# A change to a kernel

A Trainium2 kernel in raw Bass. Each change is traced through the code before it is run; then its result is given, and at the end why.

## The inputs

From the reference program:

~~~python
D_MODEL = 2048
BATCH = 1
SEQ = 512
DEPTH = 1
CTX_LEN = 256
GRID_W = 64
D_MIX = D_MODEL
D_GDN = D_MIX // 2
D_RWKV = D_MIX - D_GDN
GDN_HEAD = 128
GDN_HEADS = D_GDN // GDN_HEAD
RWKV_HEAD = 64
RWKV_HEADS = D_RWKV // RWKV_HEAD
CONV_K = 5
CHUNK = 64
LORA_W = 96
LORA_A = 96
EPS = 1e-6
GN_EPS = 64e-5
GDN_COLS = 4 * D_GDN + 4 * GDN_HEADS
RWKV_SHIFT_COLS = 3 * D_RWKV + 2 * LORA_W + 2 * LORA_A
RWKV_COLS = RWKV_SHIFT_COLS + D_RWKV
IN_COLS = GDN_COLS + RWKV_COLS
_first_inputs = first_inputs
_narrow_inputs = first_inputs
D_MIX_2 = D_MODEL
HEAD_DIM = 64
D_ATTN = D_MIX_2 // 2
D_CONV = D_MIX_2 - D_ATTN
N_Q_HEADS = D_ATTN // HEAD_DIM
N_KV_HEADS = 4
GQA_GROUP = N_Q_HEADS // N_KV_HEADS
D_KV = N_KV_HEADS * HEAD_DIM
WINDOW = 128
BLOCK = 128
CONV_WIDTH = 31
CONV_GROUPS = D_CONV // HEAD_DIM
N_BUCKETS = 32
MAX_DISTANCE = 128
LN_EPS = 1e-5
ALPHA = (2.0 * DEPTH) ** 0.25
BETA = (8.0 * DEPTH) ** -0.25
D_IN = sum(SPLIT_SIZES)
_first_inputs_2 = second_inputs
def setup_inputs(seed=0):
    out = dict(first_inputs(seed))
    for name, value in second_inputs(seed + 1).items():
        if name != "x":
            out[name + "_2"] = value
    return out
def setup_inputs(seed=0):
    import zlib
    import numpy as np
    out = dict(_drawn_inputs(seed))
    spreads = {}
    factors = {'sinks_2': 2.88, 'conv_b_2': 8.0}
    for name, (base, spread) in spreads.items():
        noise = np.random.default_rng([zlib.crc32(name.encode()), seed]).standard_normal(out[name].shape)
        drawn = base * np.exp(spread * noise) if base else spread * noise
        out[name] = jnp.asarray(drawn.astype(out[name].dtype))
    for name, factor in factors.items():
        out[name] = (out[name] * factor).astype(out[name].dtype)
    return out
~~~

## The kernel

This version passes the check below. Parts that the changes do not touch are left out, as marked.

~~~python
import math
from contextlib import ExitStack
import concourse.bass as bass
from concourse import mybir
F32 = mybir.dt.float32
F32R = mybir.dt.float32r
ALU = mybir.AluOpType
ACT = mybir.ActivationFunctionType
AX_X = mybir.AxisListType.X
P = 128
D = 2048
KT = D // P
LAT, CTX = 512, 256
TOK = LAT + CTX
GH = 8
PAIRS = 8
# ... lines 17 to 20 left out
UN = 6
# ... lines 22 to 37 left out
def program(nc, io, out):
    ctx = ExitStack()
    with ctx:
        def sb(name, shape, dtype=F32, scope=ctx):
            return scope.enter_context(nc.sbuf_tensor(name, shape, dtype))
        def pb(name, shape):
            return ctx.enter_context(nc.psum_tensor(name, shape, F32))
        def sem(name):
            return ctx.enter_context(nc.semaphore(name))
# ... lines 47 to 49 left out
        gate = sb("gate", [P, KT])
        gc = sb("gc", [P, GH, 6, UN])
        RP = sb("RP", [P, PAIRS, R_NPAR])
        mod2 = sb("mod2", [P, 48])
        csk = sb("csk", [P, 3 * KT])
# ... lines 55 to 57 left out
        first, work = ctx.enter_context(ExitStack()), ctx.enter_context(ExitStack())
        hT = mixers.enter_context(nc.sbuf_tensor("hT", [P, KT, TOK], F32, side="right"))
        ring = sb("ring", [P, RING, HK, P], scope=first)
        arena = sb("arena", [P, io["arena"]], scope=first)
# ... lines 62 to 66 left out
        C = io["cst_at"]
        ident = cst[:, C["ident"]:C["ident"] + P]
        ones = cst[:, C["ones"]:C["ones"] + P]
# ... lines 70 to 77 left out
        def pr(name, n=1, k=0):
            return par[:, Q[name] + k:Q[name] + k + n]
        gate_rows = nc.dram_tensor("gate_rows", [3, 2, GH, GT], F32, kind="Internal").ap()
# ... lines 81 to 83 left out
        ydram = nc.dram_tensor("ydram", [16, P, LAT], F32, kind="Internal").ap()
# ... lines 85 to 87 left out
        at = [0]
        def carve(*shape):
            n = 1
            for s in shape:
                n *= s
            v = env["arena"][:, at[0]:at[0] + n]
            at[0] += n
            assert at[0] <= env["arena"].shape[1], at[0]
            if len(shape) == 1:
                return v
            names = "abcd"[:len(shape)]
            return v.rearrange("p (" + " ".join(names) + ") -> p " + " ".join(names),
                               **{k: s for k, s in zip(names[1:], shape[1:])})
        S = {}
# ... lines 102 to 104 left out
        ga_d = nc.dram_tensor("ga_d", [GH, P, 3 * TOK + LAT], F32, kind="Internal").ap()
        gv_d = nc.dram_tensor("gv_d", [GH, P, TOK], F32, kind="Internal").ap()
        gs_d = nc.dram_tensor("gs_d", [GH, P, GS_N], F32, kind="Internal").ap()
        nr_d = nc.dram_tensor("nr_d", [GH, 10, P], F32, kind="Internal").ap()
        rk_d = nc.dram_tensor("rk_d", [PAIRS, 2, 3, P, 2, UN, 64], F32, kind="Internal").ap()
        rx_d = nc.dram_tensor("rx_d", [PAIRS, 2, P, 2, UN, 64], F32, kind="Internal").ap()
        rv_d = nc.dram_tensor("rv_d", [PAIRS, 2, P, 2, UN, 64], F32, kind="Internal").ap()
        re_d = nc.dram_tensor("re_d", [PAIRS, 2, P, 2, UN], F32, kind="Internal").ap()
        rb_d = nc.dram_tensor("rb_d", [PAIRS, P, LAT], F32, kind="Internal").ap()
        rz_d = nc.dram_tensor("rz_d", [PAIRS, P, LAT], F32, kind="Internal").ap()
# ... lines 115 to 122 left out
                env["arena"] = sb("arena_b", [P, GATES], scope=gates_work)
# ... lines 124 to 129 left out
                env["arena"] = sb("arena_p", [P, WORK], scope=halves_of_h)
            if prefixes == "rg":
                halves_of_h.close()
                env["arena"] = sb("arena_r", [P, CORE], scope=work)
# ... lines 134 to 140 left out
                env["arena"] = sb("arena2", [P, io["arena"] - KT * LAT - 4 * HK * P])
# ... lines 142 to 147 left out
def phase_mod(nc, e):
    io, hT, par, cst, gate, mod2, carve, pr = (e[k] for k in ("io", "hT", "par", "cst", "gate", "mod2", "carve", "pr"))
    S, pj, xu, tp8, ones, ident, rows = (e[k] for k in ("S", "pj", "xu", "tp8", "ones", "ident", "rows"))
# ... lines 151 to 272 left out
            dve.tensor_tensor(mod[:], modc[:, 0:32, 0:2], pr("b_ada", 64).rearrange("p (n s) -> p n s", s=2), ALU.add).then_inc(S["a_d"], 1)
# ... lines 274 to 285 left out
def phase_gates(nc, e):
    io, hT, carve, S, pj, rows = (e[k] for k in ("io", "hT", "carve", "S", "pj", "rows"))
# ... lines 288 to 307 left out
    with nc.Block() as block:
# ... lines 309 to 356 left out
        def _(dve):
# ... lines 358 to 383 left out
            for d in range(2):
                first = 15 if d else 0
# ... lines 386 to 428 left out
def delta_core(nc, e, free):
    io, S, xu, tp, pjl, pjc, ident, ones, lmask, incl, pr = (
# ... lines 431 to 437 left out
        at, view = [0], free[name]
        def carve(*shape):
            n = 1
            for s in shape:
                n *= s
            at[0] += n
            assert at[0] <= view.shape[1], (name, at[0], view.shape[1])
            return shaped(view[:, at[0] - n:at[0]], *shape) if len(shape) > 1 else view[:, at[0] - n:at[0]]
        return carve
    soon, carve, last = carver("soon"), carver("then"), carver("last")
    A = soon(3 * TOK + LAT)
    k_a, KB, q_a = A[:, 0:TOK], shaped(A[:, TOK:3 * TOK], 2, TOK), A[:, 3 * TOK:3 * TOK + LAT]
    G = shaped(free["G"], 2, TOK)
    ET = shaped(free["ET"], 2, UN, P)
# ... lines 452 to 455 left out
    T = carve(2, UN, P)
# ... lines 457 to 459 left out
    KL = [carve(2, UN, P) for _ in range(2)]
# ... lines 461 to 471 left out
    gate, mod2, acc = e["gate"], e["mod2"], e["arena"][:, CORE - 16 * 512:].rearrange("p (g c) -> p g c", c=512)
    shares = pjc[:, 0:64]
    NT, NX = 8, 6
    def size(l):
        return 8 << l
    def delta_sync(sp):
        def load_a(a):
            if a:
                sp.wait_ge(S["g_mt"], a)
                sp.wait_ge(S["g_d"], a)
            sp.dma_start(A, ga_d[a]).then_inc(S["g_la"], 16)
            for d in range(2):
                sp.dma_start(G[:, d, 0:LAT], gate_rows[0, d, a, 0:LAT].partition_broadcast(P)).then_inc(S["g_lg"], 16)
                sp.dma_start(G[:, d, LAT:TOK], gate_rows[0, d, a, GC:GT].partition_broadcast(P)).then_inc(S["g_lg"], 16)
# ... lines 486 to 531 left out
    def delta_tensor(pe):
# ... lines 533 to 590 left out
        def scan(m):
# ... lines 592 to 594 left out
            for j in range(UN):
# ... lines 596 to 603 left out
                for d in range(2):
                    u = G_ORDER[d][j]
                    if j == 0:
                        pe.wait_ge(S["g_tt"], m * NT + NT - 1 + d)
# ... lines 608 to 616 left out
                if j >= 2:
                    if j > 2:
                        pe.wait_ge(S["g_o"], m * 8 + 2 * (j - 2))
                    elif m:
# ... lines 621 to 627 left out
        def rest(heads_out):
            for n in range(18):
                start(1, n)
# ... lines 631 to 644 stand in the diff
        def start(a, n):
            if n == 0:
                act.wait_ge(S["g_d"], a + 1)
                act.activation(ET[:], ET[:], ACT.Relu, scale=-1.0).then_inc(S["g_e"], 1)
                act.wait_ge(S["g_e"], 2 * a + 1)
                act.activation(ET[:], ET[:], ACT.Exp, scale=-1.0)
                act.activation(tail[a % 3][:], tail[a % 3][:], ACT.Exp).then_inc(S["g_e"], 1)
        def invert(b, n):
            if n in G_TURN:
                l = G_TURN.index(n)
                s = size(l)
                for d in range(2):
                    act.wait_ge(S["g_tr"], b * NT + l * 2 + d + 1)
                    o, i = (halves(TT[b % 2][:, d], s, 1 - d), halves(tp[:, d], s, 1 - d)) if l else (T[:, d], tp[:, d])
                    act.activation(o, i, ACT.Copy).then_inc(S["g_tt"], 1)
        def norm(m, n):
# ... lines 661 to 663 left out
            elif n == 2:
# ... lines 665 to 697 left out
    def delta_vector(dve):
# ... lines 699 to 738 left out
        def invert(b, n):
# ... lines 740 to 758 left out
            elif n in (G_VALUES, G_KEYS):
                w = n - G_VALUES
                dve.wait_ge(S["g_vk"], 2 * b + w + 1)
                for d in range(2):
                    dst, c = (KL[b % 2][:, d], tail[b % 3][:, d]) if w else (bV[b % 2][:, d], gc[:, b, 2 + d])
# ... lines 764 to 817 left out
        def rest(heads_out):
            dve.memset(eps[:], 1e-6).then_inc(S["g_v0"], 1)
            for n in range(18):
                if n in OUT_DVE:
                    heads_out(OUT_DVE.index(n))
                invert(0, n) if n < 3 else None
                start(1, n)
# ... lines 825 to 837 stand in the diff
def stream(sp, e, src, half, tiles, start=0):
    ring, w_loaded, w_used = e["ring"], e["w_loaded"], e["w_used"]
    with sp.Fori(start, tiles // 2) as i:
# ... lines 841 to 845 left out
def split_weights(pool, e, done, loaded, first, halves_n):
    S, ring, w_loaded, w_used = (e[k] for k in ("S", "ring", "w_loaded", "w_used"))
    hi, lo = e["parts"]
    one = e["ones"][:, 0:1].to_broadcast([P, HK * P])
    with pool.Fori(0, halves_n // RING) as i:
        for s in range(RING):
# ... lines 852 to 854 left out
            pool.wait_ge(S[done], DONE + first + i * RING + s - 1)
            pool.tensor_tensor(h, w, one, ALU.mult).then_inc(S[done + "h"], 1)
            pool.wait_ge(S[done + "h"], first + i * RING + s + 1)
            pool.tensor_tensor(l, w, h.bitcast(F32), ALU.subtract).then_inc(w_used, 1)
def column_tile(pe, e, done, lat, ready, each=None):
    S, high, low, w_used = (e[k] for k in ("S", "high", "low", "w_used"))
    w_high, w_low = e["parts"]
    for hf in range(2):
        pe.wait_ge(w_used, ready + hf)
        wh, wl = w_high[:, hf], w_low[:, hf]
        for k in range(HK):
# ... lines 866 to 869 left out
            ah, al = high[:, kk], low[:, kk]
            pe.matmul(lat, wh[:, c], ah, start=kk == 0, stop=False)
            pe.matmul(lat, wh[:, c], al, start=False, stop=False)
# ... lines 873 to 884 stand in the diff
        eng.dma_start(e["lb_d"][:, g].rearrange("u (i j) -> i u j", j=16),
                      LT[s].rearrange("p d u t -> p (d u) t")[:, :, at:at + 16]).then_inc(S[q + "_h1"], 16)
def blocks_in(sp, e, S, q, a, LBr, LB):
    sp.wait_ge(S[q + "_h1"], 128 * a + 128)
    for d, dst in enumerate((LBr[0:48], LB[64:112])):
        sp.dma_start(dst, e["lb_d"][6 * d:6 * d + 6].rearrange("u g c -> (u g) c")).then_inc(S[q + "_h2"], 16)
# ... lines 891 to 905 left out
def begin_blocks(dve, S, q, a, ZB, first):
    if not first:
# ... lines 908 to 934 left out
def half_tile(pe, e, lat, ctxp, s, hf):
    high, low, wh, wl = (e[k] for k in ("high", "low", "wh", "wl"))
    for k in range(HK):
        kk = hf * HK + k
        for n, (w, a) in enumerate(((wh, high), (wh, low), (wl, high))):
            first, final = kk == 0 and n == 0, kk == KT - 1 and n == 2
# ... lines 941 to 945 left out
    S = e["S"]
# ... lines 947 to 951 left out
    S = e["S"]
# ... lines 953 to 968 left out
def phase_proj(nc, e):
    io, carve, S, pj, xu, tp8, blk, istk, rst, RP, pr = (
        e[k] for k in ("io", "carve", "S", "pj", "xu", "tp8", "blk", "istk", "rst", "RP", "pr"))
    C, cst, unused = (e[k] for k in ("C", "cst", "unused"))
    rk_d, rx_d, rv_d, re_d, rb_d, rz_d = (e[k] for k in ("rk_d", "rx_d", "rv_d", "re_d", "rb_d", "rz_d"))
# ... lines 974 to 1002 left out
    gate_rows, nr_d, ga_d, gv_d, gs_d, ones, ident = (
# ... lines 1004 to 1018 left out
    with nc.Block() as block:
# ... lines 1020 to 1140 left out
                    half_tile(pe, e, lats[b][:, 0:LAT], ctxs[b][:, 0:CTX] if ctx else None, 2 * b + hf, hf).then_inc(S["p_done"], 1)
# ... lines 1142 to 1218 left out
        def _(act):
# ... lines 1220 to 1229 left out
            def scaled(h, j):
                src, dst = raws[j], mixed[j]
# ... lines 1232 to 1406 left out
        def _(dve):
# ... lines 1408 to 1437 left out
                dve.tensor_tensor(sg, cs, sg, ALU.subtract).then_inc(S["p_cs"], 1)
# ... lines 1439 to 1453 left out
                dve.tensor_tensor(gi[:, 0:LAT], r, gi[:, 0:LAT], ALU.mult).then_inc(S["p_x"], 1)
# ... lines 1455 to 1529 left out
                dve.scalar_tensor_tensor(kds, r, prm(i, R_RK), kds, ALU.mult, ALU.mult).then_inc(S["p_rk"], 1)
# ... lines 1531 to 1536 left out
                dve.tensor_tensor(kds, v[:, 0:LAT], up[0][:, 0:LAT], ALU.mult).then_inc(S["p_bv"], 1)
# ... lines 1538 to 1562 left out
            for j in range(4):
                x = (raw_k, raw_v)[j % 2]
                weights(2 * j + 4)
                dve.wait_ge(S["p_ev"], j + 1)
                link(dve.tensor_scalar(lora[part, j], x[part], lc[part, j, 0:1], None, ALU.mult))
                shift(dve, lora[:, j], x, lc[:, j], 6, part)
                shift(dve, lora[:, j], x, lc[:, j], 4, part).then_inc(S["p_mix"], 1)
# ... lines 1570 to 1575 left out
            mixes(0, 1, "p_kr")
            weights(16)
            mixes(0, 2, "p_mv")
# ... lines 1579 to 1583 left out
            dve.wait_ge(S["p_mix"], 4)
            dve.wait_ge(S["p_split"], 2 * TILES)
OUT_DVE, OUT_ACT, OUT_AT = (0, 2, 4, 9), (0, 2, 4, 11), 7
def phase_rwkv(nc, e):
    io, carve, S, pj, xu, tp8, istk, RP = (
        e[k] for k in ("io", "carve", "S", "pj", "xu", "tp8", "istk", "RP"))
    rk_d, rx_d, rv_d, re_d, rb_d, rz_d, ydram, unused = (
# ... lines 1591 to 1600 stand in the diff
    RX, MB, MC = ([carve(2, NL[hh], 64) for hh in range(2)] for _ in range(3))
    eg = [carve(2, UN) for _ in range(2)]
    Xs = carve(2, UN, 32)
    e["at"][0] = max(e["at"][0], at_set + 19800)
    at_out = e["at"][0]
    Oc, osq = carve(8, 64), carve(8, 64)
# ... lines 1607 to 1615 stand in the diff
    incl64, strict64 = (bmask[:, 12 + q * 128:140 + q * 128].rearrange("p (d t) -> p d t", d=2) for q in range(2))
    rp = carve(R_NPAR)
    mean, rstd = carve(8), carve(8)
    eps = carve(1)
    arena = e["arena"]
    free = dict(Z=Z, LBr=LBr, LB=LB, ZBr=ZBr, ZB=ZB, tm=tm, bmask=bmask[:, 0:8], soon=soon, G=G, LT=delta_LT, ET=ET,
                then=arena[:, at_set:at_out], last=arena[:, at_out:at_kept])
    delta_sync, delta_tensor, delta_scalar, delta_vector = delta_core(nc, e, free)
    csk, acc = e["csk"], e["arena"][:, CORE - 16 * 512:].rearrange("p (g c) -> p g c", c=512)
# ... lines 1625 to 1629 left out
    HEADS = (slice(0, 64), slice(64, 128))
    MERGE = 3
    NT, NX = 2 * MERGE, 2 * MERGE - 2
# ... lines 1633 to 1637 left out
    def slot(hh, j, d):
        return r_slots(d, hh).index(chunk(hh, j, d))
    def lmask64(level, d):
        at = 12 + 2 * 2 * 64 + ((level - 4) * 2 + d) * 32
        return bmask[:, at:at + 32]
    def load_set(eng, a, there):
        i, hh = a // 2, a % 2
        eng.dma_start(RX[hh][:].rearrange("p d u t -> p d (u t)"), rx_d[i, hh, :, :, 0:NL[hh]].rearrange("p d u t -> p d (u t)")).then_inc(there, 16)
        eng.dma_start(KX[hh][:].rearrange("p d u t -> p (d u t)"), rk_d[i, hh, 0].rearrange("p d u t -> p (d u t)")).then_inc(there, 16)
        eng.dma_start(V[hh][:].rearrange("p d u t -> p (d u t)"), rv_d[i, hh].rearrange("p d u t -> p (d u t)")).then_inc(there, 16)
        eng.dma_start(eg[hh][:].rearrange("p d u -> p (d u)"), re_d[i, hh].rearrange("p d u -> p (d u)")).then_inc(there, 16)
    def set_there(eng, a):
        if a:
            eng.wait_ge(S["r_lp"], a * SET)
        else:
            eng.wait_ge(S["r_ls"], SET)
# ... lines 1654 to 1657 left out
    with nc.Block() as block:
        @block.gpsimd
        def _(pool):
            for n, name in enumerate(("r_y", "r_st")):
                pool.memset(unused[:, n:n + 1], 0.0).then_inc(S[name], 1)
            def weights(x):
                pool.dma_start(late[:, x % LATE], io["w_ada"][8 + x // 16, :, x % 16]).then_inc(S[f"r_lw{x % LATE}"], 16)
            for x in range(LATE):
                weights(x)
# ... lines 1667 to 1680 stand in the diff
        @block.sync
# ... lines 1682 to 1688 stand in the diff
                sp.wait_ge(S["r_y"], 1 + i)
                sp.dma_start(bv[:], rb_d[i]).then_inc(S["r_lb"], 16)
                sp.dma_start(z[:], rz_d[i]).then_inc(S["r_lb"], 16)
            def blocks_there(a):
                sp.wait_ge(S["r_pa"], a * 2 + 2)
                blocks_out(sp, e, S, "r", a, LT[a % 2], range(4))
                blocks_in(sp, e, S, "r", a, LBr, LB)
            def blocks_back(a):
                inverse_out(sp, e, S, "r", a, ZBr, ZB)
# ... lines 1698 to 1711 stand in the diff
        @block.tensor
        def _(pe):
            delta_start, delta_rest = delta_tensor(pe)
            def done(last, sem):
                for ins in last:
# ... lines 1717 to 1726 stand in the diff
                if name == "BT":
# ... lines 1728 to 1745 stand in the diff
                                          start=True, stop=True) for hs in HEADS]
# ... lines 1747 to 1754 stand in the diff
                        last = [pe.matmul(o[hs, d, u], T[hs, d, u] if l else TT[a % 2][hs, d, u], istk[hs], start=True, stop=True)
                                for hs in HEADS]
# ... lines 1757 to 1766 stand in the diff
                        last = [pe.matmul(o[hs, d, u], LT[a % 2][hs, d, u], T[hs, d, u], start=True, stop=True) for hs in HEADS]
                    done(last, "r_x")
            def right(a, l):
                o = bank(a, f"right{l}")
                for d in range(2):
                    pe.wait_ge(S["r_xs"], a * NX + (l - 1) * 2 + d + 1)
                    for u in range(UN):
# ... lines 1774 to 1786 stand in the diff
                    right(a, R_RIGHT.index(n) + 1)
            def scan(i, hh, fill):
                m = i * 2 + hh
                O = outs[i % 2]
                for j in range(UN):
                    at = [(d, chunk(hh, j, d), slot(hh, j, d)) for d in range(2)]
                    if j == 0:
                        set_there(pe, m)
                        pe.wait_ge(S["r_tt"], m * NT + NT)
                    for d, c, u in at:
                        for hs in HEADS:
                            pe.matmul(W_[hs, d], LC[hh][hs, d, u], V[hh][hs, d, u], start=d == 0, stop=False, skip_group_check=True)
                    pe.wait_ge(S["r_s"], states_by(m, j))
                    for d, c, u in at:
                        last = [pe.matmul(W_[hs, d], KX[hh][hs, d, u], St[hs, d], start=False, stop=True, skip_group_check=True) for hs in HEADS]
                    done(last, "r_w")
                    for d, c, u in at:
                        for hs in HEADS:
                            pe.matmul(DS_[hs, d], CT[hh][hs, d, u], V[hh][hs, d, u], start=d == 0, stop=False, skip_group_check=True)
                    for d, c, u in at:
                        for hs in HEADS:
                            pe.matmul(DS_[hs, d], istk[hs], St[hs, d], start=False, stop=False, skip_group_check=True)
                    for d, c, u in at:
                        if c < 8:
                            begins = hh == 0 and j == 4 and d == 0
                            if begins and i >= 2:
                                pe.wait_ge(S["r_y"], i)
# ... lines 1814 to 1833 left out
            def heads_out(i):
                pe.wait_ge(S["r_yx"], i + 1)
                for c in range(8):
                    last = [pe.matmul(outs[i % 2][hs, c], Oc[hs, c], istk[hs], start=True, stop=True) for hs in HEADS]
                done(last, "r_yt")
            def pair(i, more, first=False):
                def fill0(n):
                    prepare(i * 2 + 1, n)
                    if n == OUT_AT and not first:
# ... lines 1843 to 1850 left out
            products(0)
# ... lines 1852 to 1855 left out
                pair(i, True)
            pair(PAIRS - 1, False)
            delta_rest(lambda: heads_out(PAIRS - 1))
# ... lines 1859 to 1881 stand in the diff
                    for d in range(2):
# ... lines 1883 to 1888 stand in the diff
                    act.wait_ge(S["r_w"], m * 12 + 2 * j + 2)
                    if j:
                        act.wait_ge(S["r_sa"], m * 12 + 2 * j)
                    act.activation(W[:], W_, ACT.Copy, scale=-1.0).then_inc(S["r_wc"], 1)
                    if j == 0 and m + 1 < 2 * PAIRS:
                        load_set(act, m + 1, S["r_lp"])
                    for n in range(3 * j, 3 * j + 3):
                        fill(n)
            def heads_out(i, n):
                if n == 0:
                    act.wait_ge(S["r_oc"], i + 1)
                    act.activation(osq[:].rearrange("p c t -> p (c t)"), Oc[:].rearrange("p c t -> p (c t)"), ACT.Square).then_inc(S["r_sq"], 1)
                elif n == 1:
                    act.wait_ge(S["r_vr"], i + 1)
                    act.activation(rstd[:], rstd[:], ACT.Sqrt, bias=eps[:], scale=1.0 / 64).then_inc(S["r_sd"], 1)
                elif n == 2:
                    act.wait_ge(S["r_lb"], i * 32 + 32)
                    act.activation(zs[:], z[:], ACT.Sigmoid).then_inc(S["r_zs"], 1)
                else:
                    act.wait_ge(S["r_y"], 1 + i + 1)
                    act.dma_start(ydram[i + 8], ybuf[:]).then_inc(S["r_st"], 16)
            def pair(i, more, first=False):
# ... lines 1911 to 1930 left out
        def _(dve):
            delta_start, delta_rest = delta_vector(dve)
            n_ = [0]
            def link(ins):
                n_[0] += 1
                ins.then_inc(S["r_v"], 1)
                dve.wait_ge(S["r_v"], n_[0])
            dve.memset(eps[:], 64e-5).then_inc(S["r_v0"], 1)
            dve.memset(LB, 0.0).then_inc(S["r_v0"], 1)
            dve.wait_ge(S["r_v0"], 2)
            dve.wait_ge(S["r_b16"], 16)
            def group(a, name, n):
                hh, o = a % 2, bank(a, name)
                dve.wait_ge(S["r_q"], a * 6 + 2 * n + 2)
                dst, mask, nu = {"LC": (LC, strict64, UN), "MB": (MB, incl64, NL[hh]), "MC": (MC, incl64, NL[hh])}[name]
                dve.tensor_tensor(dst[hh][:], o[:, :, 0:nu], mask.unsqueeze(2).to_broadcast([P, 2, nu, 64]), ALU.mult).then_inc(S["r_pd"], 1)
            def spread(a):
                dve.wait_ge(S["r_h4"], 64 * a + 64)
                dve.tensor_tensor(TT[a % 2][:].rearrange("p d u (b j) -> p (d u) b j", j=16),
                                  Z[:].rearrange("p d u j -> p (d u) j").unsqueeze(2).to_broadcast([P, 2 * UN, 4, 16]),
                                  bmask[:, 8:12].unsqueeze(1).unsqueeze(3).to_broadcast([P, 2 * UN, 4, 16]), ALU.mult).then_inc(S["r_t"], 2)
            def blocks(a, n):
                if n == R_TURNED:
                    begin_blocks(dve, S, "r", a, ZB, a == 0)
                    blocks_turn(dve, S, "r", a, LBr, LB)
                for k in R_STEPS.get(n, ()):
                    step_blocks(dve, S, "r", a, k, LB, ZB, tm)
# ... lines 1958 to 1968 stand in the diff
                    for d in range(2):
                        dve.wait_ge(S["r_x"], a * 2 * NX + (l - 1) * 4 + 2 * d + 2)
                        mk = lmask64(l + 3, d).rearrange("p (n b) -> p n b", b=b).unsqueeze(1).to_broadcast([P, UN, 32 // b, b])
                        dve.tensor_tensor(Xs[:, d].rearrange("p u (n b) -> p u n b", b=b), halves(o[:, d], b, d), mk, ALU.mult).then_inc(S["r_xs"], 1)
                if n in R_RIGHT:
                    l = R_RIGHT.index(n) + 1
                    b, o = 8 << l, bank(a, f"right{l}")
                    for d in range(2):
                        dve.wait_ge(S["r_u"], a * 2 * NX + (l - 1) * 4 + 2 * d + 2)
                        v = halves(T[:, d], b, d)
                        dve.tensor_tensor(v, v, o[:, d, :, 0:32].rearrange("p u (n b) -> p u n b", b=b), ALU.add).then_inc(S["r_t"], 1)
            def scan(i, hh, fill):
                m = i * 2 + hh
                egs = eg[hh][:].rearrange("p d u -> p (d u)")
                for j in range(UN):
# ... lines 1984 to 1987 left out
                    dve.wait_ge(S["r_sa"], m * 12 + 2 * j + 2)
                    dve.tensor_copy(SA[j % 2][:], SA_).then_inc(S["r_sac"], 1)
                    fill(3 * j + 1)
                    dve.wait_ge(S["r_ds"], m * 12 + 2 * j + 2)
                    dve.tensor_tensor(St[:], DS_, egs[:, u0:u1 + 1:u1 - u0].unsqueeze(2).to_broadcast([P, 2, 64]), ALU.mult).then_inc(S["r_s"], 1)
                    fill(3 * j + 2)
            def heads_out(i, n):
                O, yT = outs[i % 2], outs[i % 2].rearrange("p c t -> p (c t)")
                if n == 0:
                    dve.wait_ge(S["r_o"], outs_by(2 * i + 1))
# ... lines 1998 to 2000 left out
                    dve.tensor_tensor(Oc[:], O, mean.unsqueeze(2).to_broadcast([P, 8, 64]), ALU.subtract).then_inc(S["r_oc"], 1)
                elif n == 1:
                    dve.wait_ge(S["r_sq"], i + 1)
                    dve.tensor_reduce(rstd[:], osq[:], AX_X, ALU.add).then_inc(S["r_vr"], 1)
                elif n == 2:
                    dve.wait_ge(S["r_sd"], i + 1)
                    link(dve.reciprocal(rstd[:], rstd[:]))
                    dve.tensor_tensor(Oc[:], Oc[:], rstd.unsqueeze(2).to_broadcast([P, 8, 64]), ALU.mult).then_inc(S["r_yx"], 1)
                    dve.wait_ge(S["r_zs"], i + 1)
                    link(dve.tensor_tensor(z[:], z[:], zs[:], ALU.mult))
                else:
                    dve.wait_ge(S["r_yt"], 2 * i + 2)
                    link(dve.scalar_tensor_tensor(bv[:], yT, rp[:, R_GG:R_GG + 1], bv[:], ALU.mult, ALU.add))
                    dve.wait_ge(S["r_st"], 1 + i * 16)
                    dve.scalar_tensor_tensor(ybuf[:], bv[:], rp[:, R_GB:R_GB + 1], z[:], ALU.add, ALU.mult).then_inc(S["r_y"], 1)
            def pair(i, more, first=False):
# ... lines 2017 to 2025 stand in the diff
                def fill1(n):
                    if more:
                        prepare(i * 2 + 2, n)
                        blocks(i * 2 + 3, n)
                    else:
                        delta_start(0, n)
                if i:
                    dve.wait_ge(S["r_s"], i * 13)
                dve.memset(St[:], 0.0).then_inc(S["r_s"], 1)
                scan(i, 0, fill0)
                scan(i, 1, fill1)
            for n in range(18):
# ... lines 2038 to 2043 stand in the diff
            pair(PAIRS - 1, False)
            delta_rest(lambda n: heads_out(PAIRS - 1, n))
def phase_out(nc, e):
    io, carve, S, pj, gate, mod2, pr, ones = (e[k] for k in ("io", "carve", "S", "pj", "gate", "mod2", "pr", "ones"))
# ... lines 2048 to 2170 left out
def phase_two(nc, e):
    io, ring, carve, S, pj, xu, tp8, pr, ones, ident, mod2, out = (
# ... lines 2173 to 2217 left out
    with nc.Block() as block:
# ... lines 2219 to 2262 left out
        def _(pe):
# ... lines 2264 to 2269 left out
            for i in range(4):
# ... lines 2271 to 2276 left out
                def scores(h):
                    if h >= 2:
                        pe.wait_ge(S["n_at"], i * 2 + h // 2)
                    hs = slice(64 * (h % 2), 64 * (h % 2) + 64)
# ... lines 2281 to 2293 left out
                def values(h):
# ... lines 2295 to 2297 left out
                    hs = slice(64 * (h % 2), 64 * (h % 2) + 64)
# ... lines 2299 to 2378 left out
        def _(act):
# ... lines 2380 to 2403 left out
            for i in range(4):
# ... lines 2405 to 2425 left out
                T = 8 * i
# ... lines 2427 to 2512 left out
        def _(dve):
# ... lines 2514 to 2539 left out
            def unit(u):
# ... lines 2541 to 2556 left out
            def gate(i, j):
# ... lines 2558 to 2640 left out
            for t in range(EARLY):
                dve.wait_ge(S["n_done"], DONE + A + 4 * BODY + 16 + EARLY + t + 1)
                dve.scalar_tensor_tensor(X[:, t], early[t], mod2[:, 32 + t:33 + t], X[:, t], ALU.mult, ALU.add).then_inc(S["z_r"], 1)
# ... lines 2644 to 2649 left out
            with dve.Fori(2, KT // 2) as i:
                for t in range(2):
                    dve.wait_ge(S["n_done"], DONE + A + 4 * BODY + 16 + i * RING + 2 * t + 2)
                    x = X[:, bass.ds(i * 2 + t, 1)].rearrange("p a t -> p (a t)")
                    dve.scalar_tensor_tensor(x, banks[t], mod2[:, bass.ds(i * 2 + t + 32, 1)], x, ALU.mult, ALU.add).then_inc(S["z_r"], 1)
# ... lines 2655 to 2659 left out
PHASES = [(phase_mod, "a"), (phase_gates, "b"), (phase_proj, "pq"), (phase_rwkv, "rg"),
          (phase_out, "o"), (phase_two, "nz")]
SEMS = """a_par a_cst a_rows a_zero a_add a_x a_sig a_sq a_ss a_eps a_rt a_scl a_xn a_h a_hc a_cs a_mc a_d a_used a_row a_turn a_w0 a_w1 a_w2 a_w3 a_w4 a_w5 a_w6 a_w7
b_h b_l b_z b_w b_out b_scan b_x b_p b_tr b_ea b_y b_v b_gc b_ex b_eg
g_b16 g_d g_ds g_e g_la g_lc g_lg g_lt g_ltc g_lv g_m g_mt g_mtc g_o g_oo g_rt g_s g_sa g_sac g_sh g_md g_sq g_ss g_st g_t g_tr g_tt g_u g_v g_v0 g_vk g_vkc g_w g_wc g_x g_xs g_y g_z g_h1 g_h2 g_h3 g_h4 g_fl g_fb g_zm
q_conv q_nc q_nl q_ns q_pre q_ps q_rc q_rows q_rw q_sig q_silu q_sq q_ss q_st q_v0 q_vs q_zs q_zz q_tr
p_bs p_bv p_bz p_cs p_done p_ev p_ex p_hi p_ka p_kr p_lo p_lw p_mix p_mv p_out p_pre p_rk p_rt p_sg p_split p_sq p_ss p_th p_v p_v0 p_vc p_vs p_vt p_vx p_w0 p_w1 p_x p_zs r_b16 r_ds r_la r_lb r_ls r_lp r_m r_o r_oc r_p r_pa r_pe r_q r_s r_sa r_sac r_sd r_sq r_st r_t r_tr r_tt r_u r_v r_v0 r_vr r_w r_wc r_x r_xs r_y r_yt r_yx r_z r_zero r_zs r_lu r_l2 r_lw0 r_lw1 r_lw2 r_lw3 r_h1 r_h2 r_h3 r_h4 r_fl r_fb r_zm r_pd
o_y0 o_y1 o_y2 o_y3 o_y4 o_y5 o_y6 o_y7 o_w o_x o_xx o_r o_ss o_sq o_v o_rt o_n o_h o_b o_bd o_bm o_done o_doneh o_yh o_yl o_hh o_hl
n_done n_doneh n_hi n_vt n_ysh n_ysl n_xa n_xs n_pw n_kv n_dup n_ev n_at n_sc n_p n_tr n_pt n_pv n_y n_ks n_cv n_m n_x n_u n_v0 n_v
z_g z_gm z_xs z_s z_sq z_ss z_u z_y z_r z_c z_rt z_n z_i z_m z_rr z_o z_st""".split()
def constants():
    import numpy as np
    cols, at, n = [], {}, 0
# ... lines 2673 to 2675 left out
        at[name] = n
# ... lines 2677 to 2680 left out
    add("ones", np.ones((P, P)))
# ... lines 2682 to 2822 left out
WORK, CORE = 14608, 49440
DV_R = 19
~~~

## The check

Each version is built for the chip and then run in the instruction-level simulator with its race detector on. The run must end, and the outputs must be finite and agree with the reference within bounds. A version can fail by a data race, a semaphore race, a deadlock, NaN or inf, wrong values, a read of memory that it has not written, or a refusal by the build. The simulator fills memory that was never written with NaN and refuses most reads of bytes that still belong to an earlier tile.

## Change 1, to the kernel above

~~~diff
--- before.py
+++ after.py
@@ -631,14 +631,13 @@
                 invert(0, n)
                 if n == OUT_AT:
                     heads_out()
-                if 1 < n:
-                    if n == 2:
-                        pe.wait_ge(S["r_lu"], 256)
-                    for q in range(4 * n - 8, 4 * n - 4):
-                        last = pe.matmul(shares[:, q:q + 1], acc[:, q // 4, q % 4 * P:q % 4 * P + P], ones[:, 0:1], start=True, stop=True)
-            last.then_inc(S["g_sh"], 1)
             for m in range(GH):
                 scan(m)
+            for q in range(64):
+                if q % 4 == 0:
+                    pe.wait_ge(S["r_lu"], 4 * q + 16)
+                last = pe.matmul(shares[:, q:q + 1], acc[:, q // 4, q % 4 * P:q % 4 * P + P], ones[:, 0:1], start=True, stop=True)
+            last.then_inc(S["g_sh"], 1)
             norm(GH - 1, 1)
         return start, rest
     def delta_scalar(act):
@@ -825,13 +824,13 @@
                 invert(0, n) if n >= 3 else None
             dve.wait_ge(S["r_st"], 1 + 16 * PAIRS)
             start(2, 0)
-            dve.wait_ge(S["g_sh"], 1)
-            dve.tensor_tensor(gate[:], shares[:, 0:KT], pr("b_ada", 96).rearrange("p (n s) -> p n s", s=2)[:, 32:48, 0], ALU.add)
-            dve.tensor_tensor(mod2[:], shares[:, KT:64], pr("b_ada2", 48), ALU.add).then_inc(S["g_md"], 1)
             for m in range(GH):
                 scan(m)
             for n in range(4, 6):
                 norm(GH - 1, n)
+            dve.wait_ge(S["g_sh"], 1)
+            dve.tensor_tensor(gate[:], shares[:, 0:KT], pr("b_ada", 96).rearrange("p (n s) -> p n s", s=2)[:, 32:48, 0], ALU.add)
+            dve.tensor_tensor(mod2[:], shares[:, KT:64], pr("b_ada2", 48), ALU.add).then_inc(S["g_md"], 1)
             dve.wait_ge(S["g_md"], 1)
         return start, rest
     return delta_sync, delta_tensor, delta_scalar, delta_vector
@@ -873,12 +872,12 @@
             last = pe.matmul(lat, wl[:, c], ah, start=False, stop=kk == KT - 1)
         last.then_inc(S[done], 1)
 STEPS = 15
-LATE = 4
-R_STEPS = {12: range(0, 3), 13: range(3, 6), 14: range(6, 9), 15: range(9, 12), 16: range(12, 15)}
-R_BT, R_CT, R_LC, R_MB, R_MC, R_SPREAD, R_NEXT, R_TURNED, R_DONE = 0, 2, 1, 3, 4, 4, 8, 12, 17
-R_TURN, R_LEFT, R_RIGHT = (5, 9, 12), (6, 10), (7, 11)
+LATE = 3
+R_STEPS = {5: range(0, 2), 6: range(2, 4), 7: range(4, 6), 8: range(6, 8), 9: range(8, 10), 11: range(10, 13), 12: range(13, 15)}
+R_SPREAD, R_BT, R_NEXT, R_LC, R_CT, R_MB, R_MC, R_TURNED, R_DONE = 0, 0, 1, 2, 4, 6, 9, 5, 12
+R_TURN, R_LEFT, R_RIGHT = (1, 7, 11), (3, 8), (5, 10)
 R_ORDER_OF = {name: n for n, name in enumerate(
-    ("BT", "LC", "CT", "MB", "MC", "turn0", "left1", "right1", "next", "turn1", "left2", "right2", "turn2"))}
+    ("BT", "turn0", "next", "LC", "left1", "CT", "right1", "MB", "turn1", "left2", "MC", "right2", "turn2"))}
 def blocks_out(eng, e, S, q, a, LT, of):
     for g in of:
         s, at = slice(16 * g, 16 * g + 16), 16 * g % LT.shape[3]
@@ -1591,10 +1590,10 @@
         e[k] for k in ("rk_d", "rx_d", "rv_d", "re_d", "rb_d", "rz_d", "ydram", "unused"))
     NL = [r_lat(0), r_lat(1)]
     unit = 2 * UN * P
-    soon, G, delta_LT = carve(3 * unit), carve(unit), carve(unit)
-    at_key = e["at"][0]
-    KA, BX, CX, T = (carve(2, UN, 64) for _ in range(4))
-    ET = e["arena"][:, at_key:at_key + unit]
+    KA, BX, CX = ([carve(2, UN, 64) for _ in range(2)] for _ in range(3))
+    soon = e["arena"][:, 0:3 * unit]
+    G, delta_LT, ET = carve(unit), carve(unit), carve(unit)
+    T = carve(2, UN, 64)
     LT = [carve(2, UN, 64) for _ in range(2)]
     at_set = e["at"][0]
     KX, V, BT, CT, LC, TT = ([carve(2, UN, 64) for _ in range(2)] for _ in range(6))
@@ -1607,9 +1606,9 @@
     z, zs, bv, ybuf = carve(LAT), carve(LAT), carve(LAT), carve(LAT)
     W, St = carve(2, 64), carve(2, 64)
     SA = [carve(2, 64) for _ in range(2)]
-    late = carve(LATE, 512)
     e["at"][0] = max(e["at"][0], at_out + 6200)
     at_kept = e["at"][0]
+    late = carve(LATE, 512)
     Z = carve(2, UN, 16)
     LBr, LB, ZBr, ZB, tm = (carve(256) for _ in range(5))
     bmask = carve(12 + 2 * 2 * 64 + 2 * 2 * 32)
@@ -1667,14 +1666,14 @@
             for x in range(256):
                 m, k = x // 16, x % 16
                 which = 0 if m < 4 else 2
-                c, a = csk[:, 3 * k + which:3 * k + which + 1], acc[:, m]
+                c, a, w = csk[:, 3 * k + which:3 * k + which + 1], acc[:, m], late[:, x % LATE]
                 pool.wait_ge(S[f"r_lw{x % LATE}"], x // LATE * 16 + 16)
                 if k == 0:
-                    pool.tensor_scalar(a, late[:, x % LATE], c, None, ALU.mult).then_inc(S["r_lu"], 1)
+                    pool.tensor_scalar(a, w, c, None, ALU.mult).then_inc(S["r_lu"], 1)
                 else:
-                    pool.tensor_scalar(late[:, x % LATE], late[:, x % LATE], c, None, ALU.mult).then_inc(S["r_l2"], 1)
+                    pool.tensor_scalar(w, w, c, None, ALU.mult).then_inc(S["r_l2"], 1)
                     pool.wait_ge(S["r_l2"], x - m)
-                    pool.tensor_tensor(a, late[:, x % LATE], a, ALU.add).then_inc(S["r_lu"], 1)
+                    pool.tensor_tensor(a, w, a, ALU.add).then_inc(S["r_lu"], 1)
                 pool.wait_ge(S["r_lu"], x + 1)
                 if x + LATE < 256:
                     weights(x + LATE)
@@ -1682,7 +1681,7 @@
         def _(sp):
             def load_a(a, of=(0, 1, 2)):
                 for q in of:
-                    dst = (KA, BX, CX)[q]
+                    dst = (KA, BX, CX)[q][a % 2]
                     sp.dma_start(dst[:].rearrange("p d u t -> p (d u t)"),
                                  rk_d[a // 2, a % 2, q].rearrange("p d u t -> p (d u t)")).then_inc(S["r_la"], 16)
             def load_rest(i):
@@ -1698,14 +1697,16 @@
                 inverse_in(sp, e, S, "r", a, Z)
             load_a(0, (0, 1))
             sp.dma_start(bmask, io["base16"]).then_inc(S["r_b16"], 16)
+            load_a(1)
             blocks_there(0)
             blocks_back(0)
             for a in range(1, 2 * PAIRS):
                 if a % 2 == 0:
                     load_rest(a // 2 - 1)
-                sp.wait_ge(S["r_q"], a * 6)
-                load_a(a)
                 blocks_there(a)
+                if a + 1 < 2 * PAIRS:
+                    sp.wait_ge(S["r_q"], a * 6)
+                    load_a(a + 1)
                 blocks_back(a)
             load_rest(PAIRS - 1)
             delta_sync(sp)
@@ -1717,10 +1718,12 @@
                     ins.then_inc(S[sem], 1)
             def products(a):
                 o = bank(a - 1, "next")
+                if a:
+                    pe.wait_ge(S["r_pe"], a * 2 - 1)
                 pe.wait_ge(S["r_la"], a * 48 + 48)
                 for d in range(2):
                     for u in range(UN):
-                        last = [pe.matmul(o[hs, d, u], BX[hs, d, u], KA[hs, d, u], start=True, stop=True) for hs in HEADS]
+                        last = [pe.matmul(o[hs, d, u], BX[a % 2][hs, d, u], KA[a % 2][hs, d, u], start=True, stop=True) for hs in HEADS]
                     done(last, "r_p")
             def group(a, name):
                 hh, o = a % 2, bank(a, name)
@@ -1728,18 +1731,15 @@
                     if a:
                         pe.wait_ge(S["r_t"], a * NT)
                 elif name == "LC":
-                    if a:
-                        pe.wait_ge(S["r_tt"], a * NT)
-                    else:
-                        pe.wait_ge(S["r_pa"], 2)
+                    pe.wait_ge(S["r_tt"], a * NT + 2)
                 elif name == "CT":
-                    pe.wait_ge(S["r_pe"], a * 2 + 1)
+                    pe.wait_ge(S["r_pd"], a * 3 + 1)
                 elif name == "MB":
-                    pe.wait_ge(S["r_pd"], a * 3 + 1)
+                    pe.wait_ge(S["r_pe"], a * 2 + 2)
                     set_there(pe, a)
                 else:
-                    pe.wait_ge(S["r_pe"], a * 2 + 2)
-                left, right = {"BT": (BX, None), "CT": (CX, None), "LC": (CX, KA), "MB": (BX, RX[hh]), "MC": (CX, RX[hh])}[name]
+                    pe.wait_ge(S["r_tt"], a * NT + 4)
+                left, right = {"BT": (BX[hh], None), "CT": (CX[hh], None), "LC": (CX[hh], KA[hh]), "MB": (BX[hh], RX[hh]), "MC": (CX[hh], RX[hh])}[name]
                 for d in range(2):
                     for u in range(NL[hh] if name in ("MB", "MC") else UN):
                         last = [pe.matmul(o[hs, d, u], left[hs, d, u], istk[hs] if right is None else right[hs, d, u],
@@ -1747,8 +1747,12 @@
                 done(last, "r_p" if right is None else "r_q")
             def turn_back(a, l):
                 o = bank(a, f"turn{l}")
-                if l == 0:
-                    pe.wait_ge(S["r_pd"], a * 3 + 2)
+                if l == 0 and a:
+                    pe.wait_ge(S["r_tt"], a * NT)
+                elif l == 0:
+                    pe.wait_ge(S["r_pa"], 2)
+                elif l == 2:
+                    pe.wait_ge(S["r_pd"], a * 3 + 3)
                 for d in range(2):
                     pe.wait_ge(S["r_t"], a * NT + l * 2 + d + 1)
                     for u in range(UN):
@@ -1757,10 +1761,12 @@
                     done(last, "r_tr")
             def left(a, l):
                 o = bank(a, f"left{l}")
-                if l == 1:
-                    pe.wait_ge(S["r_pd"], a * 3 + 3)
+                if l == 2:
+                    pe.wait_ge(S["r_pd"], a * 3 + 2)
                 elif a + 1 < 2 * PAIRS:
                     pe.wait_ge(S["r_pa"], (a + 1) * 2 + 2)
+                else:
+                    pe.wait_ge(S["r_pe"], a * 2 + 1)
                 for d in range(2):
                     pe.wait_ge(S["r_tt"], a * NT + (l - 1) * 2 + d + 1)
                     for u in range(UN):
@@ -1774,13 +1780,15 @@
                         last = [pe.matmul(o[hs, d, u, 0:32], TT[a % 2][hs, d, u], Xs[hs, d, u], start=True, stop=True) for hs in HEADS]
                     done(last, "r_u")
             def prepare(a, n):
-                for at, name in ((R_BT, "BT"), (R_LC, "LC"), (R_CT, "CT"), (R_MB, "MB"), (R_MC, "MC")):
+                if n == R_BT:
+                    group(a, "BT")
+                if n in R_TURN:
+                    turn_back(a, R_TURN.index(n))
+                if n == R_NEXT and a + 1 < 2 * PAIRS:
+                    products(a + 1)
+                for at, name in ((R_LC, "LC"), (R_CT, "CT"), (R_MB, "MB"), (R_MC, "MC")):
                     if n == at:
                         group(a, name)
-                if n == R_NEXT and a + 1 < 2 * PAIRS:
-                    products(a + 1)
-                if n in R_TURN:
-                    turn_back(a, R_TURN.index(n))
                 if n in R_LEFT:
                     left(a, R_LEFT.index(n) + 1)
                 if n in R_RIGHT:
@@ -1859,23 +1867,21 @@
         @block.scalar
         def _(act):
             delta_start, delta_rest = delta_scalar(act)
-            act.dma_start(CX[:].rearrange("p d u t -> p (d u t)"), rk_d[0, 0, 2].rearrange("p d u t -> p (d u t)")).then_inc(S["r_la"], 16)
+            act.dma_start(CX[0][:].rearrange("p d u t -> p (d u t)"), rk_d[0, 0, 2].rearrange("p d u t -> p (d u t)")).then_inc(S["r_la"], 16)
             load_set(act, 0, S["r_ls"])
             act.wait_ge(S["r_v0"], 2)
             def products(a):
                 o = bank(a - 1, "next")
                 for d in range(2):
-                    act.wait_ge(S["r_p"], a * 8 + 2 * d + 2)
+                    act.wait_ge(S["r_p"], a * 8 + 2 * d if a else 2 * d + 2)
                     act.activation(LT[a % 2][:, d], o[:, d], ACT.Copy).then_inc(S["r_pa"], 1)
                 act.wait_ge(S["r_pa"], a * 2 + 2)
                 blocks_out(act, e, S, "r", a, LT[a % 2], range(4, 8))
             def prepare(a, n):
                 if n in (R_BT, R_CT):
                     dst, name = (BT, "BT") if n == R_BT else (CT, "CT")
-                    act.wait_ge(S["r_p"], a * 8 + (6 if n == R_BT else 8))
+                    act.wait_ge(S["r_p"], a * 8 + (6 if n == R_BT else 12 if a + 1 < 2 * PAIRS else 8))
                     act.activation(dst[a % 2][:], bank(a, name), ACT.Copy).then_inc(S["r_pe"], 1)
-                if n == R_NEXT and a + 1 < 2 * PAIRS:
-                    products(a + 1)
                 if n in R_TURN:
                     l = R_TURN.index(n)
                     o, b = bank(a, f"turn{l}"), 8 << l
@@ -1883,6 +1889,8 @@
                         act.wait_ge(S["r_tr"], a * 2 * NT + l * 4 + 2 * d + 2)
                         t, s = (halves(TT[a % 2][:, d], b, 1 - d), halves(o[:, d], b, 1 - d)) if l else (T[:, d], o[:, d])
                         act.activation(t, s, ACT.Copy).then_inc(S["r_tt"], 1)
+                if n == R_NEXT and a + 1 < 2 * PAIRS:
+                    products(a + 1)
             def scan(i, hh, fill):
                 m = i * 2 + hh
                 for j in range(UN):
@@ -1958,11 +1966,11 @@
                 if n == R_DONE:
                     inverse_turn(dve, S, "r", a, ZBr, ZB)
             def prepare(a, n):
+                if n == R_SPREAD:
+                    spread(a)
                 for q, (at, name) in enumerate(((R_LC, "LC"), (R_MB, "MB"), (R_MC, "MC"))):
                     if n == at:
                         group(a, name, q)
-                if n == R_SPREAD:
-                    spread(a)
                 if n in R_LEFT:
                     l = R_LEFT.index(n) + 1
                     b, o = 8 << l, bank(a, f"left{l}")
@@ -2017,9 +2025,6 @@
                 def fill0(n):
                     if n in OUT_DVE and not first:
                         heads_out(i - 1, OUT_DVE.index(n))
-                    if first and n < 3:
-                        for q in range(R_TURNED + 2 * n, R_TURNED + 2 * n + 2):
-                            blocks(1, q)
                     prepare(i * 2 + 1, n)
                     if more:
                         blocks(i * 2 + 2, n)
@@ -2038,6 +2043,7 @@
                 blocks(0, n)
             for n in range(18):
                 prepare(0, n)
+                blocks(1, n)
             pair(0, True, True)
             for i in range(1, PAIRS - 1):
                 pair(i, True)
~~~

### Trace

1. Hunks in order.
 - `delta_tensor`: the 64 `shares` matmuls (`pjc[:, 0:64]`) move after all scans, with waits `r_lu >= 4*q+16`.
 - `delta_vector`: the `gate`/`mod2` adds and the `g_sh` wait move after the scans and norms.
 - Constants: `LATE` 4 to 3, new `R_*` turns, new PSUM order `R_ORDER_OF`.
 - `phase_rwkv` carving: `KA, BX, CX` become pairs; `soon` and `ET` are defined anew; `late` moves.
 - gpsimd: `w` names `late[:, x % LATE]`.
 - sync: `load_a` goes to slot `a % 2`; `load_a(1)` is issued early; `load_a(a+1)` follows `blocks_there(a)`.
 - tensor: new waits in `products`, `group`, `turn_back`, `left`; new order in `prepare`.
 - scalar: `r_p` counts, and `products` after the turns.
 - vector: `spread` first; `blocks(1, q)` moves from pair 0 into the prologue.

2. Does the late share loop wait for the right accumulators? Row group m is finished at x = 16m+15, which is `r_lu` = 16m+16. For q = 0, 4, 60 the waits are 16, 32, 256, and the group read is q//4. The counts hold. `shares` in `pjc` now comes after the scans; whether `pjc` still carries a live norm at that time depends on left-out lines.

3. Is the pool ring right with three slots? x = 0, 1, 2 are primed; x = 3 uses slot 0 and waits 32 on `r_lw0`. `weights(x + LATE)` follows `r_lu >= x+1`. At x = 255 the slot is 0 and the wait is 85*16+16. `r_l2 >= x - m`: at x = 17, m = 1, 16 multiplies have been issued, so 16 is exact. This holds.

4. Do the `r_p` counts match the new order? `products(0)` gives 4, BT makes 6, `products(1)` makes 10, CT makes 12. For a = 1 ACT waits `8 + 2d` = 8, 10; these are exact. BT(1) waits 14 and PE has given 10+2 = 12 in set 0 plus 2 = 14. CT waits a*8+12 = 20: 14+4+2 = 20. For a = 15 there is no next: 8*15+8 = 128, which is the total. All agree.

5. Are the two PSUM buffers reused safely? The old waits fit an alternation by order number, 13 per set. In the new order each use needs the use two places earlier drained:
 - BT needs right2(a-1): `r_t >= a*6`.
 - turn0 needs turn2(a-1): `r_tt >= a*6`.
 - next needs BT: `r_pe >= a*2-1` in terms of the new a.
 - LC needs turn0: `r_tt >= a*6+2`.
 - left1 needs next: `r_pa >= 2a+4`, or BT by `r_pe >= 2a+1` in the last set.
 - CT needs LC: `r_pd >= 3a+1`. MB needs CT: `r_pe >= 2a+2`.
 - turn1 follows right1 by the per-direction `r_t`; left2 needs MB (`3a+2`); MC needs turn1 (`6a+4`); turn2 needs MC (`3a+3`).
 - right1 and right2 follow the lefts through `r_xs`, direction by direction, as old turn1 followed right1.
 PE emission by n (0 BT; 1 turn0, next; 2 LC; 3 left1; 4 CT; 5 right1; 6 MB; 7 turn1; 8 left2; 9 MC; 10 right2; 11 turn2) is the order listed. The text of `bank` is left out, but nothing printed disagrees.

6. Can `lb_d` be overwritten early? ACT stores blocks of set a+1 after `products(a+1)`, and that stands behind turn0(a) on ACT, which needs `spread(a)` and therefore the finished inverse of a. The order closes by that chain.

7. Are input slots overwritten early? `load_a(a+1)` overwrites set a-1's slot after `r_q >= a*6`, which means MC(a-1) has completed. Matmuls complete in program order, so BT, LC and CT of a-1 are done too. Memory is safe.

8. What does `products(0)` count? It waits `r_la >= 48`. `load_a(0, (0, 1))` gives 32, ACT's CX[0] gives 16, and the new `load_a(1)` adds 48 with no wait between. The count of 48 can therefore include set 1's transfers. The Trainium skill's DMA page, on the semaphore step of 16, warns that two DMAs in flight on one semaphore can satisfy a wait before the first has landed. Formerly `load_a(1)` stood behind `r_q >= 6`. For later a, `r_q >= a*6` implies `products(a)` passed its wait, so only the start is exposed. This is a possible fault, depending on completion order and on how strictly the detector treats it.

9. Do the earlier block turns still agree with SP's order? SP, for even a, runs `load_rest(a // 2 - 1)`, then `blocks_there(a)`. `load_rest(i)` begins with `sp.wait_ge(S["r_y"], 1 + i)`.
 - a = 2: `load_rest(0)` waits `r_y >= 1`, met by the pool memset.
 - a = 4: `load_rest(1)` waits `r_y >= 2`.
 The second `r_y` increment is DVE's `heads_out(0, 3)`, the `ybuf` write. It is called in pair 1's `fill0` at n = `OUT_DVE[3]` = 9.

10. What does DVE do before n = 9 in pair 1's `fill0`? It runs `prepare(3, n)` and `blocks(4, n)` for n = 0..8. At n = 5, `R_TURNED`, `blocks(4, 5)` calls `blocks_turn(..., LBr, LB)`. The data in LBr and LB for set 4 come from `blocks_in(4)`, counted on `r_h2`, issued only by SP in `blocks_there(4)`. The wait line inside the helper is left out; it must consume that load, since no other engine passes the completion on.

11. Following it: DVE at n = 5 waits for set 4's block load. SP has not issued it, being held at `r_y >= 2`. `r_y` reaches 2 only at DVE's n = 9, later in the same in-order stream. Could another engine raise `r_y`? ACT only waits on it before the `ydram` store, and the pool gives one. The old `R_TURNED` = 12 lay after 9, so the old order had no cycle. Here the cycle closes on every schedule.

12. Is pair 0 free of it? `blocks(1, n)` in the prologue needs `blocks_there(1)`, odd, no `load_rest`. `blocks(2, 5)` has `r_y >= 1`. `load_a(2)` waits `r_q >= 6`, met after n = 9 of set 0, before `blocks_back(1)`; DVE needs that only at `spread(1)`. So the run gets to pair 1.

13. Space: the inputs grow by three sets of 768 floats while `soon` overlaps them; `late` shrinks and moves past `at_kept`. The total cannot be formed from printed lines.

14. Weighing: the `r_la` sharing at the start is a possible semaphore race. The SP/DVE cycle through `r_y` and the set 4 block load is certain. The forecast is a hang in pair 1, with the semaphore race as the chief alternative.

Verdict before the run: it deadlocks (chance of passing: 4 in 100).

### Result

The version failed with a semaphore race.

~~~text
SemaphoreRace: PE (I-9760) waits for semaphore $153 r_la >= 48, which can be met by SP (I-9143) (incremented it to 16), Activation (I-20664) (incremented it to 32), SP (I-9144) (incremented it to 48) and also by SP (I-9146) (incremented it to 64), SP (I-9147) (incremented it to 80), SP (I-9148) (incremented it to 96): on hardware the wait may pass after either.
~~~

## Trying a fix

Step 8 found this: the early `load_a(1)` supplies `r_la` increments to 64, 80 and 96, unordered against the wait for 48 in `products(0)`. Behind `blocks_there(0)`, whose `r_pa` wait follows that wait, they are ordered. The `load_rest` cycle of steps 9 to 11 is mended too.

~~~diff
--- before.py
+++ after.py
@@ -1698,14 +1698,14 @@
             load_a(0, (0, 1))
             sp.dma_start(bmask, io["base16"]).then_inc(S["r_b16"], 16)
+            blocks_there(0)
             load_a(1)
-            blocks_there(0)
             blocks_back(0)
             for a in range(1, 2 * PAIRS):
-                if a % 2 == 0:
-                    load_rest(a // 2 - 1)
                 blocks_there(a)
                 if a + 1 < 2 * PAIRS:
                     sp.wait_ge(S["r_q"], a * 6)
                     load_a(a + 1)
+                if a % 2 == 0:
+                    load_rest(a // 2 - 1)
                 blocks_back(a)
             load_rest(PAIRS - 1)
~~~

`r_pa >= 2` follows the PE's `r_la` wait, so set 1's increments come after it. `load_rest` now stands between the block load that the vector engine needs at turn 5 and the inverse finished at turn 12; `r_y` rises at turn 9, so the cycle opens. No count changes. A risk remains: `soon` now lies over the input slots while `delta_sync` starts early. Chance of passing: 52 in 100.

The patched version passed the check.

The run confirms that the patched version passes the check; it was not run on a chip. The patch cures the race and gives up issuing `load_a(1)` ahead of `blocks_there(0)`; the double slots stay. A wait for `r_p >= 4` just before the old place would also order it, since those increments follow the wait in `products(0)`; that was not run. The `load_rest` move was not tested alone, and that the vector engine needs the block load at turn 5 rests on a left-out helper.

## Why change 1 failed

An increment that a wait did not count, and that can fill the count, must be ordered after the wait, or after the increments that it counted. The Trainium skill's DMA page adds that completion is not FIFO per issuing engine, so issue order gives neither. Before the change the `r_pa` wait in `blocks_there(0)`, and after it `sp.wait_ge(S["r_q"], a * 6)`, supplied it for `load_a(1)`. A chip could multiply set 0 data that has not arrived. That harm is not run.

The trace in hindsight. Step 8 found the exact cause, with the right counts, but called it "a possible fault, depending on completion order and on how strictly the detector treats it". The wait is ambiguous whenever nothing orders the increments, and `load_a(1)` had no wait before it.

Step 14 then ranked the cycle of steps 9 to 11 first as "certain". `products(0)` belongs to set 0 at the start of the phase, while that cycle needs pair 1, so the race is met first whatever follows.

The cycle agrees with the printed lines: `blocks(4, 5)` comes before `OUT_DVE[3]` = 9, and `load_rest(1)` waits `r_y >= 2` ahead of `blocks_there(4)`. It is likely real, but it rests on the wait inside a left-out helper, and no run showed it, since the race stopped the failing version. The patched version does not have it: `load_rest` now follows `blocks_there(a)` and `load_a(a + 1)`, and `blocks_back(4)` is needed only after n = 9.

To carry over. When a change prefetches the next buffer's DMA earlier, check that the new DMA's increments are ordered after the wait for the previous buffer on the same semaphore, or after the increments which that wait counts; otherwise they can fill the count. Rank such an unordered count above a deadlock that the run can reach only later.
